# A change to a kernel

A Trainium2 kernel in raw Bass. Each change is traced through the code before it is run; then its result is given, and at the end why.

## The inputs

From the reference program:

~~~python
D_MODEL = 1024
BATCH = 1
SEQ = 2048
DEPTH = 1
DEC_BATCH = 8
DEC_SEQ = 8
PAST_LEN = 4096
PAGE_SIZE = 128
HD = 64
N_ATT_HEADS = D_MODEL // 128
ATT_WIDTH = N_ATT_HEADS * HD
MLSTM_HEADS = 4
MLSTM_WIDTH = D_MODEL - ATT_WIDTH
MLSTM_HD = MLSTM_WIDTH // MLSTM_HEADS
ROT_DIM = HD // 4
ROPE_THETA = 500000.0
DILATED = ((128, 1), (512, 4), (2048, 16))
MAX_WINDOW = 2048
BLOCK = 128
CONV_W = 4
CHUNK = 128
D_FF = 4 * D_MODEL
EPS = 1e-6
IN_SIZES = (ATT_WIDTH, ATT_WIDTH, ATT_WIDTH, 2 * MLSTM_WIDTH, MLSTM_WIDTH, MLSTM_WIDTH, 2 * MLSTM_HEADS)
IN_COLS = sum(IN_SIZES)
IN_SPLITS = tuple(int(s) for s in np.cumsum(IN_SIZES)[:-1])
kernel_name = 'dilated_swa_mlstm_hybrid_step'
_drawn_inputs = setup_inputs
def setup_inputs(seed: int = 0) -> dict:
    key = jax.random.key(seed)
    ks = jax.random.split(key, 20)
    nrm = jax.random.normal
    wb = min(MAX_WINDOW, PAST_LEN)
    f_bias = jnp.linspace(3.0, 6.0, MLSTM_HEADS, dtype=jnp.float32)[None, :] + 0.1 * nrm(ks[9], (DEPTH, MLSTM_HEADS))
    i_bias = 0.1 * nrm(ks[10], (DEPTH, MLSTM_HEADS))
    return {
        'x_prompt': nrm(ks[0], (BATCH, SEQ, D_MODEL), jnp.float32),
        'x_sample': nrm(ks[1], (DEC_BATCH, DEC_SEQ, D_MODEL), jnp.float32),
        'cache_win_k': nrm(ks[2], (DEPTH, DEC_BATCH, wb, N_ATT_HEADS, HD), jnp.float32),
        'cache_win_v': nrm(ks[3], (DEPTH, DEC_BATCH, wb, N_ATT_HEADS, HD), jnp.float32),
        'state_conv': nrm(ks[4], (DEPTH, DEC_BATCH, CONV_W - 1, 2 * MLSTM_WIDTH), jnp.float32),
        'state_C': 0.2 * nrm(ks[5], (DEPTH, DEC_BATCH, MLSTM_HEADS, MLSTM_HD, MLSTM_HD), jnp.float32),
        'state_n': 0.2 * nrm(ks[6], (DEPTH, DEC_BATCH, MLSTM_HEADS, MLSTM_HD), jnp.float32),
        'state_m': jax.random.uniform(ks[7], (DEPTH, DEC_BATCH, MLSTM_HEADS), jnp.float32, 0.0, 4.0),
        'norm1_g': 1.0 + 0.01 * nrm(ks[8], (DEPTH, D_MODEL)),
        'w_in': nrm(ks[11], (DEPTH, D_MODEL, IN_COLS)) * D_MODEL ** -0.5,
        'b_gate': jnp.concatenate([i_bias, f_bias], axis=-1),
        'w_conv': nrm(ks[12], (DEPTH, CONV_W, 2 * MLSTM_WIDTH)) * CONV_W ** -0.5,
        'b_conv': 0.01 * nrm(ks[13], (DEPTH, 2 * MLSTM_WIDTH)),
        'mh_norm_g': 1.0 + 0.01 * nrm(ks[14], (DEPTH, MLSTM_WIDTH)),
        'w_out': nrm(ks[15], (DEPTH, D_MODEL, D_MODEL)) * D_MODEL ** -0.5,
        'norm2_g': 1.0 + 0.01 * nrm(ks[16], (DEPTH, D_MODEL)),
        'w_up': nrm(ks[17], (DEPTH, D_MODEL, D_FF)) * D_MODEL ** -0.5,
        'w_down': nrm(ks[18], (DEPTH, D_FF, D_MODEL)) * D_FF ** -0.5,
        'norm_f_g': 1.0 + 0.01 * nrm(ks[19], (D_MODEL,)),
    }
def setup_inputs(seed=0):
    import zlib
    import numpy as np
    out = dict(_drawn_inputs(seed))
    spreads = {}
    factors = {'norm1_g': 2.942,
     'mh_norm_g': 45.689,
     'norm2_g': 32.355,
     'norm_f_g': 32.677,
     'b_conv': 8.0}
    for name, (base, spread) in spreads.items():
        noise = np.random.default_rng([zlib.crc32(name.encode()), seed]).standard_normal(out[name].shape)
        drawn = base * np.exp(spread * noise) if base else spread * noise
        out[name] = __import__('jax').numpy.asarray(drawn.astype(out[name].dtype))
    for name, factor in factors.items():
        out[name] = (out[name] * factor).astype(out[name].dtype)
    return out
~~~

## The kernel

This version passes the check below. Parts that the changes do not touch are left out, as marked.

~~~python
import numpy as np
import concourse.bass as bass
from concourse import mybir
from contextlib import ExitStack
F32 = mybir.dt.float32
F32R = mybir.dt.float32r
BF16 = mybir.dt.bfloat16
ALU = mybir.AluOpType
ACT = mybir.ActivationFunctionType
AX = mybir.AxisListType
P = 128
D = 1024
KC = D // P
SEQ = 2048
DEC_B, DEC_T = 8, 8
# ... lines 16 to 19 left out
H, HD = 8, 64
# ... lines 21 to 38 left out
class Chain:
    def __init__(self, eng, sem):
        self.eng, self.sem, self.n, self.moved = eng, sem, 0, 0
    def mark(self, ins):
        ins.then_inc(self.sem, 1)
        self.n += 1
    def wait(self):
        self.eng.wait_ge(self.sem, self.n + self.moved)
    def link(self, ins):
        self.mark(ins)
        self.wait()
    def loop(self, trips, per):
        return _ChainLoop(self, trips, per)
class _ChainLoop:
    def __init__(self, chain, trips, per):
        self.chain, self.trips, self.per = chain, trips, per
# ... lines 55 to 58 left out
        self.chain.moved = i * self.per
# ... lines 60 to 63 left out
        self.chain.n = self.start + self.trips * self.per
        self.chain.moved = 0
        return self.fori.__exit__(*e)
class Norm:
    def __init__(self, nc, sem, tag, rows_of, xb, xn, small, gain, hi, lo, tr, ident):
        self.nc, self.rows_of, self.xb, self.xn, self.small, self.gain = nc, rows_of, xb, xn, small, gain
        self.hi, self.lo, self.tr, self.ident = hi, lo, tr, ident
        self.x_in = [sem(f"{tag}_x_in{s}") for s in range(2)]
        self.ssq, self.var, self.root, self.xn_ready, self.turned, self.hi_ready, self.lo_ready = (
            sem(f"{tag}_{n}") for n in ("ssq", "var", "root", "xn", "turned", "hi", "lo"))
    def load(self, sp, T, s, first):
        if not first:
            sp.wait_ge(self.xn_ready, T - 1)
        sp.dma_start(self.xb[:, s], self.rows_of(T)).then_inc(self.x_in[s], 16)
# ... lines 78 to 128 left out
    def sync_group(self, sp, n, between=None):
# ... lines 130 to 164 left out
    def pe_group(self, pe, n, after=None):
# ... lines 166 to 169 left out
def split_products(nc, out, pairs, last_inc=None, before=None, part=None):
    n = len(pairs)
    for k in part or range(n):
        ah, al, bh, bl = pairs[k]
        if before:
            before(k)
        nc.tensor.matmul(out, ah, bh, start=(k == 0), stop=False)
        nc.tensor.matmul(out, ah, bl, start=False, stop=False)
        ins = nc.tensor.matmul(out, al, bh, start=False, stop=(k == n - 1))
    if last_inc is not None and k == n - 1:
        ins.then_inc(last_inc, 1)
    return ins
# ... lines 182 to 188 left out
        ins = nc.tensor.matmul(out, a, bl, start=False, stop=(k == n - 1))
# ... lines 190 to 192 left out
def project(K):
    nc, sem = K.nc, K.sem
    GT0, GN = (0, 8), (8, 9)
    SPLIT = 8 * P
    W = KC * 512
    RAW_AT = 3 * W + 2 * D
    ACC_AT = RAW_AT + 2 * (4 + SPLIT)
    with ExitStack() as ctx:
        def sb(name, shape, dt=F32):
            return ctx.enter_context(nc.sbuf_tensor("p1_" + name, shape, dt))
# ... lines 203 to 207 left out
        w_hi = [sb("w_hi0", [P, KC, 512], F32R), front("w_hi1", W, [P, KC, 512], F32R)]
        w_lo = [sb("w_lo0", [P, KC, 512], F32R), front("w_lo1", 2 * W, [P, KC, 512], F32R)]
# ... lines 210 to 235 left out
        bank = [ctx.enter_context(nc.psum_tensor(f"p1_bank{i}", [P, 512], F32)) for i in range(8)]
        ident = K.ident
        wq_in, wt_in, hi_half, lo_half = sem("p1_wq_in"), sem("p1_wt_in"), sem("p1_hi_half"), sem("p1_lo_half")
        gain_in = sem("p1_gain_in")
        const_in, hi_ready, lo_ready = sem("p1_const_in"), sem("p1_w_hi"), sem("p1_w_lo")
# ... lines 241 to 249 left out
        xv = K.x.rearrange("(t p) d -> t p d", p=P)
# ... lines 251 to 330 left out
        def _(pool):
# ... lines 332 to 335 left out
            def lo(E, dst, hi, src):
                pool.wait_ge(hi_ready, E + 1)
                nc.gpsimd.tensor_tensor(dst, src, hi.bitcast(F32), ALU.subtract).then_inc(lo_ready, 1)
# ... lines 339 to 511 left out
        def _(dve):
# ... lines 513 to 515 left out
            def lo_first(g):
                dve.wait_ge(lo_ready, 13 * g + 8)
                for e, (rounded, split) in enumerate(((hi_half, lo_half), (hi_ready, lo_ready))):
                    dve.wait_ge(rounded, (5 * g + 1, 13 * g + 9)[e])
                    k = slice(4 * e, 4 * e + 4)
                    v.tensor_tensor(w_lo[0][:, k], w_raw[:, k], w_hi[0][:, k].bitcast(F32), ALU.subtract).then_inc(split, 1)
# ... lines 522 to 550 left out
            def tile_out(g, b, j, t, kind):
# ... lines 552 to 560 left out
                st = stage[:, slot].rearrange("p (h d) -> p h d", h=H)
# ... lines 562 to 625 left out
        def _(pe):
            pe.wait_ge(K.ident_ready, K.ident_value)
            def gates(g, q, part=None):
                at, w = GC[g][q], GW[g][q]
                stacked_products(nc, bank[GB[q]][0:LO_AT + 8, 0:w],
                                 [(wg[:, k], hT_hi[:, k, at:at + w], hT_lo[:, k, at:at + w]) for k in range(KC)],
                                 gate_mm, part=part)
# ... lines 633 to 662 left out
            def tokens(g, b, j, turn=False):
                n = GN[g]
                for t in range(n):
# ... lines 666 to 672 left out
                    def split(k):
                        if t == 0 and k in (0, 4):
                            pe.wait_ge((lo_half, lo_ready)[k // 4], b + (5 * g + 1, 13 * g + 9)[k // 4])
# ... lines 676 to 731 left out
        self.K, self.bank = K, bank
# ... lines 733 to 756 left out
        K, s, t = self.K, self.s, self.t
# ... lines 758 to 763 left out
        K, nc, s, t = self.K, self.K.nc, self.s, self.t
# ... lines 765 to 772 left out
        K, nc, s = self.K, self.K.nc, self.s
# ... lines 774 to 781 left out
        K, nc, s, t = self.K, self.K.nc, self.s, self.t
# ... lines 783 to 792 left out
        K, nc, s, t = self.K, self.K.nc, self.s, self.t
# ... lines 794 to 811 left out
        own = self.own = Chain(act, s["act_step"])
# ... lines 813 to 816 left out
        A, s, t, own = self.K.nc.scalar.activation, self.s, self.t, self.own
# ... lines 818 to 822 left out
        own.mark(A(self.WTI, self.MP, ACT.Exp, bias=self.NGT))
# ... lines 824 to 826 left out
        chain = self.chain = Chain(dve, s["own"])
# ... lines 828 to 834 left out
        s, chain = self.s, self.chain
# ... lines 836 to 840 left out
        s, t, chain = self.s, self.t, self.chain
# ... lines 842 to 851 left out
        K, s, RP = self.K, self.s, self.RP
# ... lines 853 to 920 left out
def mix_prompt(K):
    nc, sem = K.nc, K.sem
    HW = HD + 2
# ... lines 924 to 926 left out
    with ExitStack() as ctx:
        def sb(name, shape, dt=F32):
            return ctx.enter_context(nc.sbuf_tensor("mx_" + name, shape, dt))
# ... lines 930 to 942 left out
        part = [front(f"part{a}", 2, H, HW) for a in range(3)]
# ... lines 944 to 1126 left out
        def _(act):
# ... lines 1128 to 1142 left out
            def weights(m):
                act.wait_ge(s["arg"], m + 1)
                if m:
                    after(act, T.taken["S", m - 1, 0])
                for h in range(MH):
                    ins = A(wm[:, h], arg[:, h], ACT.Exp, bias=K.tab_p[:, 0, MH * m + h:MH * m + h + 1])
                ins.then_inc(s["wm"], 1)
# ... lines 1150 to 1224 left out
                    taken_out(v.tensor_tensor(scT[:], rot[T.bank(("S", m, 0))][:].rearrange("p (h t) -> p h t", h=MH), wm[:], ALU.mult))
# ... lines 1226 to 1273 left out
                    taken_out(v.tensor_copy(probsT[:, g % 2, 512:1024], rot[T.bank(("pt", g, 1))][:]))
# ... lines 1275 to 1281 left out
        def _(pe):
# ... lines 1283 to 1310 left out
            def turn(g):
                for i in range(2):
                    pe.wait_ge(s["exps"], 2 * g + i + 1)
                    group = ("pt", g, i)
                    out = open_group(group)
                    for k in range(4):
                        ins = tp(out[:, P * k:P * (k + 1)], probs[:, g % 2, 512 * i + P * k:512 * i + P * (k + 1)], K.ident[:])
                    made(ins)
# ... lines 1319 to 1371 left out
class OutHead:
    def __init__(self, K):
        place, sem = K.place, K.sem
        self.K = K
        self.w_hi = place("out_w_hi", 0, [P, KC, D], F32R)
        at = REC_AT
        self.w_raw = place("out_w_raw", at, [P, KC, D])
        self.w_lo = place("out_w_lo", at, [P, KC, D], F32R)
        self.pt = [place("out_pt0", at + 8192, [P, 3, H, HD + 2]), place("out_pt1", SHARED_AT, [P, 3, H, HD + 2])]
        ma0, mb0 = place("out_ma0", at + 9776, [P, AW]), place("out_mb0", at + 10288, [P, AW])
        self.st = place("out_st", at + 10800, [P, 2, 8, 3, H])
# ... lines 1383 to 1385 left out
        self.ma, self.mb = (ma0, ma1), (mb0, mb1)
        self.xt = [place(f"out_xt{q}", at + 512 + D * q, [P, D]) for q in range(3)]
        self.prod = place("out_prod", at + 3584, [P, 3, H, HD])
        self.mT_hi = place("out_mT_hi", at + 5120, [P, 2, KC, P], F32R)
        self.mT_lo = place("out_mT_lo", at + 7168, [P, 2, KC, P], F32R)
        self.xn = place("out_xn", at + 9216, [P, D])
        self.small = place("out_small", at + 10240, [P, 8])
        self.prod_first = place("out_prod_first", TOP, [P, 3, H, HD])
        self.xg = place("out_xg", TOP + 17408, [P, D])
        self.w_in = [sem(f"out_w_in{q}") for q in range(4)]
        self.w_hi_ready = [sem(f"out_w_hi{q}") for q in range(4)]
# ... lines 1397 to 1408 stand in the diff
    def rest(self, eng, engine, q):
        eng.wait_ge(self.w_hi_ready[q], 1)
        engine.tensor_tensor(self.w_lo[:, 2 * q:2 * q + 2], self.w_raw[:, 2 * q:2 * q + 2],
                             self.w_hi[:, 2 * q:2 * q + 2].bitcast(F32), ALU.subtract).then_inc(self.w_lo_ready[q], 1)
    def exp(self, act, t):
        act.wait_ge(self.shifted, t + 1)
        S = self.st[:, t % 2]
        self.K.nc.scalar.activation(S[:, 1], S[:, 1], ACT.Exp).then_inc(self.exps, 1)
    def shift(self, dve, chain, t):
        v, p = self.K.nc.vector, t % 2
        neg, S = self.pt[p][:, :, :, HD + 1], self.st[:, p]
        dve.wait_ge(self.tile_in[p], 32 * (t // 2) + 32)
# ... lines 1421 to 1436 stand in the diff
        chain.link(ins)
        chain.link(v.tensor_tensor(prod[:, 0], prod[:, 0], prod[:, 1], ALU.add))
        v.tensor_tensor(self.ma[p][:].rearrange("p (h d) -> p h d", h=H), prod[:, 0], prod[:, 2],
                        ALU.add).then_inc(self.mixed, 1)
        dve.wait_ge(self.mixed, t + 1)
class MlpHead:
    def __init__(self, K):
        place, sem = K.place, K.sem
# ... lines 1445 to 1483 left out
class Turns:
# ... lines 1485 to 1500 left out
    def turned(self, kind, b, i):
# ... lines 1502 to 1517 left out
def mix_sample(K):
    nc, sem = K.nc, K.sem
# ... lines 1520 to 1524 left out
    with ExitStack() as ctx:
        def sb(name, shape, dt=F32):
            return ctx.enter_context(nc.sbuf_tensor("sm_" + name, shape, dt))
        O = K.out
# ... lines 1529 to 1550 left out
        st = sb("st", [P, 2, 8])
# ... lines 1552 to 1561 left out
        hh = knew[:].rearrange("p (h d) -> p h d", h=MH)
        sq = qs[:].rearrange("p (h d) -> p h d", h=MH)
# ... lines 1564 to 1570 stand in the diff
            "hb_ready", "fin", "rows_out", "turned", "copied_a", "copied_d", "scores", "masked", "maxed", "exps", "inverse",
            "summed", "o_ready", "vnew_in", "kwm", "n_turned", "n_rows")}
# ... lines 1573 to 1575 left out
        block = ctx.enter_context(nc.Block(no_gpsimd_drain=True))
# ... lines 1577 to 1579 left out
        DC = [[part[i:i + 3] for i in range(0, 16, 3)] for part in DC]
# ... lines 1581 to 1583 left out
        def _(sp):
# ... lines 1585 to 1606 left out
            for b in range(DEC_B - 1):
                if b + 2 < DEC_B:
                    sp.wait_ge(s["turned"], T.turned("k", b, 11))
                    load_k(b + 2)
                if b == 5:
# ... lines 1612 to 1614 left out
                    for q in range(2):
                        O.load_w(sp, q)
# ... lines 1617 to 1632 stand in the diff
                sp.dma_start(K.mix[S0:S0 + NS, HD * h:HD * (h + 1)].rearrange("(b t) d -> t b d", t=DEC_T),
                             osb[r:r + DEC_T, :, HD * e:HD * (e + 1)]).then_inc(K.mix_out, 16)
            sp.wait_ge(s["rows_out"], 32)
        @block.gpsimd
        def _(pool):
            g = nc.gpsimd
            own = Chain(pool, s["pool_own"])
# ... lines 1640 to 1657 left out
            pool.wait_ge(s["turned"], T.turned("k", 6, 11))
            for q in range(3):
                pool.wait_ge(O.w_in[q], 16)
                g.tensor_copy(O.w_hi[:, 2 * q:2 * q + 2], O.w_raw[:, 2 * q:2 * q + 2]).then_inc(O.w_hi_ready[q], 1)
# ... lines 1662 to 1665 left out
        def _(act):
# ... lines 1667 to 1669 left out
            def keys(b):
                for x in range(0, 12, 2):
                    n = 3 * b + x // 4
                    act.wait_ge(s["turned"], T.turned("k", b, x))
                    if x % 4 == 0 and n >= 2:
                        act.wait_ge(s["scores"], 4 * ((n - 2) // 3) + (n - 2) % 3 + 1)
                    A(kT[:, n % 2, :, P * (x % 4):P * (x % 4 + 1)], bank[T.bank("k", b, x)][:].rearrange("p (h c) -> p h c", h=PAIRS),
                      ACT.Copy).then_inc(s["copied_a"], 1)
            def exps(b):
                p = b % 2
                act.wait_ge(s["maxed"], b + 1)
                A(pr[:, p], pr[:, p], ACT.Exp, bias=st[:, p, 4:5], accum_out=st[:, p, 5:6]).then_inc(s["exps"], 1)
            def probs(b):
                for i in (0, 2):
                    act.wait_ge(s["turned"], T.turned("p", b, i))
                    if i == 0 and b:
                        act.wait_ge(s["summed"], b)
                    A(pT[:, 4 * i:4 * i + 4], bank[T.bank("p", b, i)][:].rearrange("p (x r) -> p x r", x=4),
                      ACT.Copy).then_inc(s["copied_a"], 1)
            act.wait_ge(s["turned"], T.turned("q", 0, 0))
# ... lines 1690 to 1704 left out
            for e in range(2):
                ins = A(num[:, 2 * e:2 * e + 2], bank[ML[e]][0:NS, 0:2 * VW].rearrange("p (h c) -> p h c", h=2), ACT.Copy)
# ... lines 1707 to 1710 left out
            for b in range(2, DEC_B):
                keys(b)
                probs(b - 1)
                exps(b)
                if b == 2:
# ... lines 1716 to 1724 stand in the diff
            chain = Chain(dve, s["own"])
            def bc(ap, w):
                return ap.rearrange("p (h a) -> p h a", a=1).broadcast_to([NS, MH, w])
            def keys(b, ci):
                for x in (4 * ci + 1, 4 * ci + 3):
                    n = 3 * b + ci
                    dve.wait_ge(s["turned"], T.turned("k", b, x))
# ... lines 1732 to 1735 left out
            def masked(b, c):
# ... lines 1737 to 1739 left out
                if c == 0 and b >= 2:
                    dve.wait_ge(s["turned"], T.turned("p", b - 2, 3))
                table = mask[:, 512 * c:512 * (c + 1)] if c < 3 else mask_new[:, b]
                v.tensor_tensor_reduce(pr[:, p, 512 * c:512 * c + w], bank[SC[n % 2]][:, 0:w], table, 1.0, 2 * NEG,
                                       ALU.add, ALU.max, st[:, p, c:c + 1]).then_inc(s["masked"], 1)
            def maxed(b):
                p = b % 2
                dve.wait_ge(s["masked"], 4 * b + 4)
                v.reduce_max(st[:, p, 4:5], st[:, p, 0:4], AX.X, negate=True).then_inc(s["maxed"], 1)
# ... lines 1749 to 1756 left out
            def probs(b):
                for i in (1, 3):
                    dve.wait_ge(s["turned"], T.turned("p", b, i))
                    if i == 1 and b:
                        dve.wait_ge(s["summed"], b)
# ... lines 1762 to 1766 left out
            def second_half(b, between=None):
                p = b % 2
                probs(b)
                if between:
                    between()
                dve.wait_ge(s["exps"], b + 1)
                v.reciprocal(st[:, p, 6:7], st[:, p, 5:6]).then_inc(s["inverse"], 1)
                dve.wait_ge(s["summed"], b + 1)
                dve.wait_ge(s["inverse"], b + 1)
                v.tensor_scalar(osb[:, b], bank[PV][:, 0:2 * HD], st[:, p, 6:7], None, ALU.mult).then_inc(s["o_ready"], 1)
# ... lines 1777 to 1792 left out
            dve.wait_ge(s["turned"], T.turned("new", 0, 0))
# ... lines 1794 to 1834 left out
            v.tensor_tensor(obs[:], hh.rearrange("p h d -> p (h d)"), obs[:], ALU.mult).then_inc(s["hb_ready"], 1)
            dve.wait_ge(s["n_turned"], 1)
# ... lines 1837 to 1850 stand in the diff
            ident = K.ident
# ... lines 1852 to 1855 left out
            def keys(b, ci):
                p = b % 2
                for x in range(4 * ci, 4 * ci + 4):
# ... lines 1859 to 1861 left out
                    ins.then_inc(s["turned"], 1)
# ... lines 1863 to 1883 left out
            def second_half(b):
                p = b % 2
                pe.wait_ge(s["exps"], b + 1)
                for i in range(4):
                    dst = open_group("p", b, i)
                    if i < 3:
                        for k in range(4):
                            x = 4 * i + k
                            ins = tp(dst[:, P * k:P * (k + 1)], pr[:, p, P * x:P * (x + 1)], ident[:])
                    else:
                        ins = mm(dst[0:NS, 0:P], pr[:, p, OLD:KEYS], ident[:], start=True, stop=True)
                    ins.then_inc(s["turned"], 1)
                pe.wait_ge(v_in[p], 32 * (b // 2 + 1))
                if b == 0:
                    pe.wait_ge(s["vnew_in"], 16)
                else:
                    pe.wait_ge(s["o_ready"], b)
                after(pe, T.out("p", b, 2))
                after(pe, T.out("p", b, 3))
                for x in range(KT):
                    w = rows(x)
                    for c in range(PAIRS):
                        ins = mm(bank[PV][QW * c:QW * (c + 1), 0:2 * HD], pT[0:w, x, QW * c:QW * (c + 1)],
                                 vin[p][:, x, P * c:P * (c + 1)] if x < 12 else vnew[:, P * c:P * (c + 1)],
                                 start=(x == 0), stop=(x == KT - 1))
                ins.then_inc(s["summed"], 1)
# ... lines 1910 to 1918 left out
            for kind, src in (("q", qs), ("new", knew)):
                for c in range(PAIRS):
                    ins = tp(bank[T.bank(kind, 0, 0)][:, NS * c:NS * (c + 1)], src[:, c * P:(c + 1) * P], ident[0:NS, 0:NS])
                ins.then_inc(s["turned"], 1)
            tp(bank[ML[0]][:, 0:BH], n32[:], ident[0:BH, 0:BH]).then_inc(s["pe_ml"], 1)
# ... lines 1924 to 1951 left out
            second_half(1)
# ... lines 1953 to 1955 left out
            tp(bank[ML[0]][0:BH, 0:MD], Cs[:, :, MD:VW].rearrange("p e a -> p (e a)"), ident[:])
            tp(bank[ML[0]][0:MH, MD:2 * MD], K.C[:, :, MD:VW].rearrange("p h a -> p (h a)"), ident[:]).then_inc(s["n_turned"], 1)
            second_half(2)
            for b in range(4, DEC_B):
# ... lines 1960 to 1965 stand in the diff
    HEAD = 6
# ... lines 1967 to 1989 stand in the diff
                if t + 2 < NP:
                    O.load(sp, t + 2)
                if t + 2 == NP:
                    sp.wait_ge(K.mix_out, 16 * H)
                    sp.dma_start(O.ma[0][0:NS], K.mix[SEQ:NT, 0:AW]).then_inc(rows_in, 16)
                    sp.dma_start(O.mb[0][0:NS], K.mix[SEQ:NT, AW:D]).then_inc(rows_in, 16)
                if 1 <= t and t + 2 <= NP:
                    if t - 1 < HEAD:
# ... lines 1998 to 2004 stand in the diff
        @block.gpsimd
        def _(pool):
            g = nc.gpsimd
            pool.wait_ge(gain_in, 16)
            for n in range(HEAD):
                pool.wait_ge(added, 2 * n + 2)
                if n:
                    pool.wait_ge(scaled, n)
                g.tensor_tensor(xg[:], xt[n % 3][:], M.gain2[:], ALU.mult).then_inc(gained, 1)
            pool.wait_ge(M.wu_hi_ready, 1)
            g.tensor_tensor(M.wu_lo0[:], M.wu_raw[:], M.wu_hi0[:].bitcast(F32), ALU.subtract).then_inc(M.wu_lo_ready, 1)
        @block.scalar
        def _(act):
            A = nc.scalar.activation
            nc.scalar.preload_act_table_set(LN_EXP)
            def hi(t):
                p, w = t % 2, width(t)
                act.wait_ge(turned, t + 1)
                if t >= 2:
                    act.wait_ge(prod_mm, 2 * t - 2)
                for e in range(2):
                    ins = A(O.mT_hi[:, p, 4 * e:4 * e + 4, 0:w],
                            bank[2 * p + e][:].rearrange("p (k c) -> p k c", k=4)[:, :, 0:w], ACT.Copy)
                ins.then_inc(hi_ready, 1)
            def store(t):
                act.wait_ge(added, 2 * t + 2)
                act.dma_start(K.x2[t * P:(t + 1) * P, :], xt[t % 3][:]).then_inc(x2_out[t % 3], 16)
            def norm_hi(n):
                p = (n + 1) % 2
                act.wait_ge(n_turned, n + 1)
                for e in range(2):
# ... lines 2036 to 2043 stand in the diff
                    act.wait_ge(added, 2 * n + 2)
                    if n:
                        act.wait_ge(n_turned, n)
                    A(xn[:], xt[n % 3][:], ACT.Square, accum_out=small[:, 0:1]).then_inc(ssq, 1)
# ... lines 2048 to 2051 left out
                if 0 <= t - 1 < HEAD:
                    n = t - 1
                    act.wait_ge(var, n + 1)
                    A(small[:, 2:3], small[:, 1:2], ACT.Ln).then_inc(root, 1)
                    act.wait_ge(root, 2 * n + 1)
# ... lines 2057 to 2063 stand in the diff
                    act.wait_ge(newton, n + 1)
                    act.wait_ge(gained, n + 1)
                    A(xn[:], xg[:], ACT.Copy, scale=small[:, 7:8]).then_inc(scaled, 1)
                if t == HEAD + 5:
                    act.wait_ge(M.wu_in, 16)
                    A(M.wu_hi0[:], M.wu_raw[:], ACT.Copy).then_inc(M.wu_hi_ready, 1)
        @block.vector
        def _(dve):
# ... lines 2072 to 2074 left out
            def lo(t):
                p, w = t % 2, width(t)
                dve.wait_ge(hi_ready, t + 1)
                for e in range(2):
                    dst = O.mT_lo[:, p, 4 * e:4 * e + 4, 0:P] if t < NP else O.mT_hi[:, p, 4 * e:4 * e + 4, NS:2 * NS]
                    ins = v.tensor_tensor(dst,
                                          bank[2 * p + e][:].rearrange("p (k c) -> p k c", k=4)[:, :, 0:w],
                                          O.mT_hi[:, p, 4 * e:4 * e + 4, 0:w].bitcast(F32), ALU.subtract)
                ins.then_inc(lo_ready, 1)
            def add(t):
                rows, x = width(t), xt[t % 3]
                dve.wait_ge(x_in[t % 3], 16 * (t // 3) + 16)
                for e in range(2):
                    dve.wait_ge(prod_mm, 2 * t + e + 1)
                    v.tensor_tensor(x[0:rows, 512 * e:512 * e + 512], x[0:rows, 512 * e:512 * e + 512],
                                    bank[4 + 2 * (t % 2) + e][0:rows, :], ALU.add).then_inc(added, 1)
            def add_last():
                x, part = xt[NP % 3], slice(0, NS)
                dve.wait_ge(x_in[NP % 3], 16 * (NP // 3) + 16)
                for e in range(2):
                    dve.wait_ge(prod_mm, 2 * NP + e + 1)
                    cols, ps = slice(512 * e, 512 * e + 512), bank[4 + 2 * (NP % 2) + e]
                    chain.link(v.tensor_tensor(x[part, cols], x[part, cols], ps[0:NS, :], ALU.add))
                    v.tensor_tensor(x[part, cols], x[part, cols], ps[NS:2 * NS, :], ALU.add).then_inc(added, 1)
            def norm_lo(n):
                p = (n + 1) % 2
                dve.wait_ge(n_hi, n + 1)
                for e in range(2):
                    ins = v.tensor_tensor(M.hT_lo[:, 4 * e:4 * e + 4, P * n:P * (n + 1)],
                                          bank[2 * p + e][:].rearrange("p (k c) -> p k c", k=4),
                                          M.hT_hi[:, 4 * e:4 * e + 4, P * n:P * (n + 1)].bitcast(F32), ALU.subtract)
                ins.then_inc(n_lo, 1)
            def inverse_root(n):
                q = small
                dve.wait_ge(root, 2 * n + 2)
                chain.link(v.tensor_scalar(q[:, 5:6], q[:, 3:4], q[:, 3:4], q[:, 1:2], ALU.mult, ALU.mult))
                chain.link(v.tensor_scalar(q[:, 6:7], q[:, 5:6], -0.5, 1.5, ALU.mult, ALU.add))
# ... lines 2112 to 2121 stand in the diff
                elif t - 1 == NP:
                    add_last()
                if t + 2 < NP:
                    O.shift(dve, chain, t + 2)
# ... lines 2126 to 2130 left out
                if 0 <= t - 1 < HEAD:
# ... lines 2132 to 2138 stand in the diff
            def turn(t):
                p, w = t % 2, width(t)
                if t < NP:
                    pe.wait_ge(O.mixed, t + 1)
                else:
                    pe.wait_ge(rows_in, 32)
                if t >= 2:
                    pe.wait_ge(lo_ready, t - 1)
                if 0 <= t - 3 < HEAD:
                    pe.wait_ge(n_lo, t - 2)
                for k in range(KC):
                    m = (O.ma if k < 4 else O.mb)[p]
                    ins = nc.tensor.transpose(bank[2 * p + k // 4][:, (k % 4) * P:(k % 4) * P + w],
                                              m[0:w, (k % 4) * P:(k % 4 + 1) * P], K.ident[0:w, 0:w])
                ins.then_inc(turned, 1)
            def norm_turn(n):
                p = (n + 1) % 2
                pe.wait_ge(scaled, n + 1)
                pe.wait_ge(lo_ready, n + 2)
                for k in range(KC):
                    ins = nc.tensor.transpose(bank[2 * p + k // 4][:, (k % 4) * P:(k % 4 + 1) * P],
                                              xn[:, k * P:(k + 1) * P], K.ident[:])
# ... lines 2161 to 2169 stand in the diff
                    pe.wait_ge(added, 2 * t + e - 3)
                if t == NP:
                    stacked_products(nc, bank[4 + 2 * p + e][:],
                                     [(O.mT_hi[:, p, k], O.w_hi[:, k, 512 * e:512 * e + 512],
                                       O.w_lo[:, k, 512 * e:512 * e + 512]) for k in range(KC)], prod_mm)
# ... lines 2175 to 2183 stand in the diff
                products(t, 1)
                if 0 <= t - 1 < HEAD:
                    norm_turn(t - 1)
def mlp(K):
    nc, sem = K.nc, K.sem
# ... lines 2189 to 2191 left out
    G = len(GN)
    with ExitStack() as ctx:
        def sb(name, shape, dt=F32):
            return ctx.enter_context(nc.sbuf_tensor("mlp_" + name, shape, dt))
# ... lines 2196 to 2207 left out
        u_hi = [sb(f"u_hi{s}", [P, 2, 6 * P], F32R) for s in range(2)]
        u_lo = [sb(f"u_lo{s}", [P, 2, 6 * P], F32R) for s in range(2)]
# ... lines 2210 to 2216 stand in the diff
        up_mm, u2_ready, u_hi_ready, u_lo_ready = sem("mlp_up_mm"), sem("mlp_u2"), sem("mlp_u_hi"), sem("mlp_u_lo")
        relu_done, gain_f_in = sem("mlp_relu"), sem("mlp_gain_f_in")
        down_mm, summed, own = sem("mlp_down_mm"), sem("mlp_summed"), sem("mlp_own")
# ... lines 2220 to 2222 left out
        xv = K.x2.rearrange("(t p) d -> t p d", p=P)
        N0 = GN[0]
        x_in = [sem(f"mlp_n_x_in{p}") for p in range(2)]
        ssq, var, root, newton, gained, scaled, n_turned, n_hi, n_lo = (
            sem("mlp_n_" + n) for n in ("ssq", "var", "root", "newton", "gained", "scaled", "turned", "hi", "lo"))
        TURNS = {(14, 3): 0, (14, 5): 1, (15, 0): 2, (15, 1): 3, (15, 2): 4, (15, 3): 5}
        block = ctx.enter_context(nc.Block(no_gpsimd_drain=True))
        @block.sync
        def _(sp):
# ... lines 2232 to 2236 left out
            def load_x(T):
                if T >= 2:
                    sp.wait_ge(scaled, T - 1)
                sp.dma_start(xb[:, T % 2], xv[N0 + T]).then_inc(x_in[T % 2], 16)
# ... lines 2241 to 2287 left out
        def _(pool):
# ... lines 2289 to 2295 left out
            def split_u(g, E, s):
                w = PIECE[g]
                for k in range(4):
# ... lines 2299 to 2301 left out
                    cols = slice(w * q, end - NS if g == G - 1 and q else end)
# ... lines 2303 to 2309 left out
            for g in range(G):
                split_u(g, FB * g, 0)
                def step(f, j, up=True, down=True, u=True):
                    E = f + FB * g
# ... lines 2314 to 2335 left out
        def _(act):
# ... lines 2337 to 2348 left out
            def round_u(g, E, s, used=None):
# ... lines 2350 to 2359 left out
                for k in range(4):
# ... lines 2361 to 2364 left out
                    cols = slice(w * q, w * q + w)
# ... lines 2366 to 2423 left out
            for g in range(G):
# ... lines 2425 to 2433 left out
                def step(f, j, up=True, down=True, u=True):
                    E = f + FB * g
# ... lines 2436 to 2469 left out
        def _(dve):
# ... lines 2471 to 2495 left out
            def add_last():
                t = GN[G - 1] - 1
                dve.wait_ge(down_mm, GN[G - 1] * FB + DB[G - 1])
                for part in (slice(0, NS), slice(NS, 2 * NS)):
                    for e in range(2):
                        cols = slice(512 * e, 512 * e + 512)
# ... lines 2502 to 2585 left out
        def _(pe):
# ... lines 2587 to 2605 left out
            def down(g, f, s, turn=False):
# ... lines 2607 to 2609 left out
                for t in range(n):
                    done = n * f + (DB[g] + t)
                    if not (isinstance(f, int) and f == 0 and t < 2):
                        pe.wait_ge(summed, done - 1 if t else done)
# ... lines 2614 to 2644 left out
def mixers(K):
    with ExitStack() as ctx:
        def sb(name, shape):
            return ctx.enter_context(K.nc.sbuf_tensor("shared_" + name, shape, F32))
        K.k_first = K.place("k_first", 0, [P, 12, AW])
        K.C = sb("C", [P, MH, MD + 1])
        K.qs, K.knew = sb("qs", [NS, AW]), sb("knew", [NS, AW])
        K.mq, K.mkk = sb("mq", [P, MH, NS]), sb("mkk", [P, MH, NS])
        K.n32 = sb("n32", [DEC_B * MH, MD])
        K.state_out, K.mix_out = K.sem("state_out"), K.sem("mix_out")
        K.to_mlp = MlpHead(K)
        K.mlp_sems = K.sem_count()
        K.out = OutHead(K)
# ... lines 2658 to 2663 stand in the diff
    ("x", (ROWS, D)), ("norm1_g", (D,)), ("rot", (P, 2, TILES, 2 * ROT)), ("w_gate", (P, KC, 8)), ("b_gate", (8,)),
    ("w_conv", (P, 8, CONVW)), ("b_conv", (P, 8)), ("k_scale", (P, 8)), ("state_conv", (24, 2 * MW)),
# ... lines 2666 to 2681 left out
def hybrid_step(nc, ins, outs, debug=None):
    K = Kernel()
    K.nc, K.o = nc, outs
    K.x, K.norm1_g, K.rot, K.w_gate, K.b_gate = (ins[n] for n in ("x", "norm1_g", "rot", "w_gate", "b_gate"))
    K.w_conv, K.b_conv, K.k_scale, K.state_conv = (ins[n] for n in ("w_conv", "b_conv", "k_scale", "state_conv"))
    K.w_qk, K.w_tok, K.ins = ins["w_qk"], ins["w_tok"], ins
    K.new_conv_prompt = outs["conv_prompt"].rearrange("a b w c -> (a b w) c")
    K.new_conv_sample = outs["conv_sample"].rearrange("a b w c -> (a b w) c")
# ... lines 2690 to 2692 left out
    K.proj = dram("proj", (5, ROWS, AW))
    K.win = {KK: outs["win_k_prompt"].rearrange("a z s h d -> (a z s) (h d)"),
             VK: outs["win_v_prompt"].rearrange("a z s h d -> (a z s) (h d)")}
    K.qkt = dram("qkt", (8, P, NT))
    K.dram = dram
    K.parts = dram("parts", (3, SEQ, H * (HD + 2)))
    K.mix = dram("mix", (ROWS, D))
    K.x2 = dram("x2", (ROWS, D))
    K.gate_rows = dram("gate_rows", (2, NCH * MH, P))
    K.gate_sample = dram("gate_sample", (2, DEC_B * MH, DEC_T))
    K.ng_rows = dram("ng_rows", (NCH * MH, P))
    K.ng_sample = dram("ng_sample", (DEC_B * MH, DEC_T))
    with ExitStack() as ctx:
        stage_sems = []
# ... lines 2707 to 2713 stand in the diff
        K.wti = ctx.enter_context(nc.sbuf_tensor("wti", [P, (NCH + DEC_B) * MH], F32))
        K.ident_ready, K.ident_value = ctx.enter_context(nc.semaphore("ident_ready")), 2
        with nc.Block(no_gpsimd_drain=True) as block:
            @block.gpsimd
            def _(pool):
                nc.gpsimd.memset(K.ident[:], 0.0).then_inc(K.ident_ready, 1)
                pool.wait_ge(K.ident_ready, 1)
                nc.gpsimd.affine_select(out=K.ident[:], in_=K.ident[:], compare_op=ALU.not_equal, fill=1.0, base=0,
# ... lines 2722 to 2726 left out
        K.end_stage, K.sem_count = end_stage, lambda: len(stage_sems)
        front_at = K.front_at = -(-nc.sbuf_base // 32) * 32
        with nc.sbuf_tensor("front", [P, FRONT], F32):
# ... lines 2730 to 2737 left out
def lay_out(i):
    c = np.ascontiguousarray
    w_in = np.asarray(i["w_in"])[0]
    cols = lambda a, n: w_in[:, a:a + n].reshape(KC, P, n).transpose(1, 0, 2)
# ... lines 2742 to 2785 left out
    ins = {n: nc.dram_tensor("in_" + n, s, F32, kind="ExternalInput").ap() for n, s in INPUTS}
    outs = {n: nc.dram_tensor("out_" + n, s, F32, kind="ExternalOutput").ap() for n, s in OUTPUTS}
# ... lines 2788 to 2790 left out
~~~

## The check

Each version is built for the chip and then run in the instruction-level simulator with its race detector on. The run must end, and the outputs must be finite and agree with the reference within bounds. A version can fail by a data race, a semaphore race, a deadlock, NaN or inf, wrong values, a read of memory that it has not written, or a refusal by the build. The simulator fills memory that was never written with NaN and refuses most reads of bytes that still belong to an earlier tile.

## Change 1, to the kernel above

~~~diff
--- before.py
+++ after.py
@@ -1397,12 +1397,47 @@
         self.w_lo_ready = [sem(f"out_w_lo{q}") for q in range(4)]
         self.tile_in = [sem(f"out_tile_in{q}") for q in range(2)]
         self.shifted, self.exps, self.mixed, self.own = (sem("out_" + n) for n in ("shifted", "exps", "mixed", "own"))
+        self.x_in = [sem(f"out_x_in{q}") for q in range(3)]
+        self.turned, self.hi_ready, self.lo_ready, self.prod_mm = (
+            sem("out_" + n) for n in ("turned", "hi", "lo", "prod_mm"))
     def load_w(self, sp, q):
         sp.dma_start(self.w_raw[:, 2 * q:2 * q + 2], self.K.ins["w_out"][:, 2 * q:2 * q + 2, :]).then_inc(self.w_in[q], 16)
     def load(self, sp, t):
         K, p, rows = self.K, t % 2, slice(t * P, (t + 1) * P)
         sp.dma_start(self.pt[p][:], K.parts[:, rows, :].rearrange("a p (h c) -> p a h c", h=H)).then_inc(self.tile_in[p], 16)
         sp.dma_start(self.mb[p][:], K.mix[rows, AW:D]).then_inc(self.tile_in[p], 16)
+    def load_x(self, sp, t):
+        sp.dma_start(self.xt[t % 3][:], self.K.x[t * P:(t + 1) * P, :]).then_inc(self.x_in[t % 3], 16)
+    def turn_first(self, pe, t, bank):
+        pe.wait_ge(self.mixed, t + 1)
+        for k in range(KC):
+            m = (self.ma if k < 4 else self.mb)[t]
+            ins = self.K.nc.tensor.transpose(bank[2 * t + k // 4][:, (k % 4) * P:(k % 4 + 1) * P],
+                                             m[:, (k % 4) * P:(k % 4 + 1) * P], self.K.ident[:])
+        ins.then_inc(self.turned, 1)
+    def hi_first(self, act, t, bank):
+        act.wait_ge(self.turned, t + 1)
+        for e in range(2):
+            ins = self.K.nc.scalar.activation(self.mT_hi[:, t, 4 * e:4 * e + 4],
+                                              bank[2 * t + e][:].rearrange("p (k c) -> p k c", k=4), ACT.Copy)
+        ins.then_inc(self.hi_ready, 1)
+    def lo_first(self, dve, t, bank):
+        dve.wait_ge(self.hi_ready, t + 1)
+        for e in range(2):
+            ins = self.K.nc.vector.tensor_tensor(self.mT_lo[:, t, 4 * e:4 * e + 4],
+                                                 bank[2 * t + e][:].rearrange("p (k c) -> p k c", k=4),
+                                                 self.mT_hi[:, t, 4 * e:4 * e + 4].bitcast(F32), ALU.subtract)
+        ins.then_inc(self.lo_ready, 1)
+    def products_first(self, pe, e, bank, part):
+        cols = slice(512 * e, 512 * e + 512)
+        def split(k):
+            if e == 0 and k % 2 == 0:
+                pe.wait_ge(self.w_lo_ready[k // 2], 1)
+        if e == 0:
+            pe.wait_ge(self.lo_ready, 1)
+        split_products(self.K.nc, bank[4 + e][:],
+                       [(self.mT_hi[:, 0, k], self.mT_lo[:, 0, k], self.w_hi[:, k, cols], self.w_lo[:, k, cols])
+                        for k in range(KC)], self.prod_mm, split, part=part)
     def round(self, act, q):
         act.wait_ge(self.w_in[q], 16)
         self.K.nc.scalar.activation(self.w_hi[:, 2 * q:2 * q + 2], self.w_raw[:, 2 * q:2 * q + 2], ACT.Copy).then_inc(self.w_hi_ready[q], 1)
@@ -1421,16 +1456,22 @@
         chain.link(v.tensor_tensor(S[:, 0, 0], neg[:, 0], neg[:, 1], ALU.min))
         chain.link(v.tensor_tensor(S[:, 0, 1], S[:, 0, 0], neg[:, 2], ALU.min))
         v.tensor_tensor(S[:, 1], S[:, 0, 1:2].broadcast_to([P, 3, H]), neg, ALU.subtract).then_inc(self.shifted, 1)
-    def combine(self, dve, chain, t):
+    def weights(self, dve, chain, t):
         v, p = self.K.nc.vector, t % 2
         q, S = self.pt[p], self.st[:, p]
-        prod = self.prod if t else self.prod_first
         dve.wait_ge(self.exps, t + 1)
         chain.link(v.tensor_tensor(S[:, 3], S[:, 1], q[:, :, :, HD], ALU.mult))
         chain.link(v.tensor_tensor(S[:, 4, 0], S[:, 3, 0], S[:, 3, 1], ALU.add))
         chain.link(v.tensor_tensor(S[:, 4, 1], S[:, 4, 0], S[:, 3, 2], ALU.add))
         chain.link(v.reciprocal(S[:, 4, 2], S[:, 4, 1]))
         chain.link(v.tensor_tensor(S[:, 2], S[:, 1], S[:, 4, 2:3].broadcast_to([P, 3, H]), ALU.mult))
+    def combine(self, dve, chain, t):
+        self.weights(dve, chain, t)
+        self.blend(dve, chain, t)
+    def blend(self, dve, chain, t):
+        v, p = self.K.nc.vector, t % 2
+        q, S = self.pt[p], self.st[:, p]
+        prod = self.prod if t else self.prod_first
         for a in range(3):
             ins = v.tensor_tensor(prod[:, a], q[:, a, :, 0:HD],
                                   S[:, 2, a].rearrange("p (h d) -> p h d", d=1).broadcast_to([P, H, HD]), ALU.mult)
@@ -1564,7 +1605,7 @@
         maskS = rec("maskS", NS, NS)
         seq1 = rec("seq1", NS, DEC_B)
         sm = rec("sm", NS, 10, MH)
-        bank = [ctx.enter_context(nc.psum_tensor(f"sm_bank{i}", [P, 512], F32)) for i in range(8)]
+        bank = K.bank
         SC, PV, ML = (3, 4), 5, (6, 7)
         s = {n: sem("sm_" + n) for n in (
             "arg_in", "ml_in", "C_in", "C_out", "tab_in", "clear", "pe_ml", "act_ml", "own", "pool_own", "dC", "C_new",
@@ -1617,16 +1658,20 @@
                 if b:
                     sp.wait_ge(s["summed"], b)
                     load_v(b + 1)
+                if b == 5:
+                    for q in range(2, 4):
+                        O.load_w(sp, q)
+                    for t in range(2):
+                        O.load(sp, t)
                 if b == 3:
                     sp.wait_ge(s["hb_ready"], 1)
                     sp.dma_start(K.mix[S0:S0 + NS, AW:D], obs[:]).then_inc(s["fin"], 16)
                     sp.wait_ge(s["n_rows"], 1)
                     sp.dma_start(K.o["n_sample"][0].rearrange("b h d -> (b h) d"), n32[:]).then_inc(s["fin"], 16)
                     sp.dma_start(K.o["n_prompt"][0, 0], qs[0:MH, 0:MD]).then_inc(s["fin"], 16)
-            for q in range(2, 4):
-                O.load_w(sp, q)
-            for t in range(2):
-                O.load(sp, t)
+            sp.wait_ge(s["summed"], DEC_B - 1)
+            for t in range(3):
+                O.load_x(sp, t)
             sp.wait_ge(s["o_ready"], DEC_B)
             for h in range(H):
                 r, e = QW * (h // 2) + DEC_T * (h % 2), h % 2
@@ -1716,9 +1761,12 @@
                     act.wait_ge(s["own"], MEAN_SQUARE)
                     own.link(A(sm[:, 3], sm[:, 2], ACT.Ln))
                     own.link(A(sm[:, 4], sm[:, 3], ACT.Exp, scale=-0.5))
+            O.exp(act, 0)
             probs(DEC_B - 1)
-            O.exp(act, 0)
             O.round(act, 3)
+            O.hi_first(act, 0, bank)
+            O.exp(act, 1)
+            O.hi_first(act, 1, bank)
         @block.vector
         def _(dve):
             v = nc.vector
@@ -1837,14 +1885,19 @@
             chain.link(v.tensor_copy(n32[:], bank[ML[0]][0:BH, 0:MD]))
             v.tensor_copy(qs[0:MH, 0:MD], bank[ML[0]][0:MH, MD:2 * MD]).then_inc(s["n_rows"], 1)
             second_half(2)
+            O.chain = Chain(dve, O.own)
+            def first_weights():
+                O.shift(dve, O.chain, 0)
+                O.weights(dve, O.chain, 0)
             for b in range(4, DEC_B):
                 first_half(b)
-                second_half(b - 1)
-            O.chain = Chain(dve, O.own)
-            def first_tile():
-                O.shift(dve, O.chain, 0)
-                O.combine(dve, O.chain, 0)
-            second_half(DEC_B - 1, first_tile)
+                second_half(b - 1, first_weights if b == DEC_B - 1 else None)
+            second_half(DEC_B - 1, lambda: O.blend(dve, O.chain, 0))
+            O.shift(dve, O.chain, 1)
+            O.lo_first(dve, 0, bank)
+            O.rest(dve, v, 3)
+            O.combine(dve, O.chain, 1)
+            O.lo_first(dve, 1, bank)
         @block.tensor
         def _(pe):
             mm, tp = nc.tensor.matmul, nc.tensor.transpose
@@ -1960,6 +2013,12 @@
                 first_half(b)
                 second_half(b - 1)
             second_half(DEC_B - 1)
+            O.turn_first(pe, 0, bank)
+            O.products_first(pe, 0, bank, range(KC))
+            pe.wait_ge(s["o_ready"], DEC_B)
+            O.products_first(pe, 1, bank, range(4))
+            O.turn_first(pe, 1, bank)
+            O.products_first(pe, 1, bank, range(4, KC))
 def project_out(K):
     nc, sem = K.nc, K.sem
     NP = SEQ // P
@@ -1967,23 +2026,18 @@
     with ExitStack() as ctx:
         O, M = K.out, K.to_mlp
         xt, xn, small, xg = O.xt, O.xn, O.small, O.xg
-        bank = [ctx.enter_context(nc.psum_tensor(f"out_bank{i}", [P, 512], F32)) for i in range(8)]
-        x_in = [sem(f"out_x_in{q}") for q in range(3)]
+        bank = K.bank
+        x_in = O.x_in
         rows_in = sem("out_rows_in")
         x2_out = M.x2_out
-        turned, hi_ready, lo_ready, prod_mm, added = (sem("out_" + n) for n in ("turned", "hi", "lo", "prod_mm", "added"))
+        turned, hi_ready, lo_ready, prod_mm, added = O.turned, O.hi_ready, O.lo_ready, O.prod_mm, sem("out_added")
         gain_in, ssq, var, root, newton, gained, scaled, n_turned, n_hi, n_lo = (
             sem("out_n_" + n) for n in ("gain_in", "ssq", "var", "root", "newton", "gained", "scaled", "turned", "hi", "lo"))
         block = ctx.enter_context(nc.Block(no_gpsimd_drain=True))
-        xv = K.x.rearrange("(t p) d -> t p d", p=P)
         def width(t):
             return P if t < NP else NS
         @block.sync
         def _(sp):
-            def load_x(t):
-                sp.dma_start(xt[t % 3][:], xv[t]).then_inc(x_in[t % 3], 16)
-            for t in range(3):
-                load_x(t)
             sp.dma_start(M.gain2[:], K.ins["norm2_g"].partition_broadcast(P)).then_inc(gain_in, 16)
             for t in range(NP + 1):
                 sp.wait_ge(turned, t + 1)
@@ -1998,7 +2052,7 @@
                         sp.wait_ge(ssq, t)
                         sp.wait_ge(gained, t)
                     sp.wait_ge(x2_out[(t - 1) % 3], 16 * ((t - 1) // 3 + 1))
-                    load_x(t + 2)
+                    O.load_x(sp, t + 2)
                 if t == HEAD + 3:
                     sp.wait_ge(scaled, HEAD)
                     sp.dma_start(M.wu_raw[:], K.ins["w_up"][0]).then_inc(M.wu_in, 16)
@@ -2036,8 +2090,6 @@
                     ins = A(M.hT_hi[:, 4 * e:4 * e + 4, P * n:P * (n + 1)],
                             bank[2 * p + e][:].rearrange("p (k c) -> p k c", k=4), ACT.Copy)
                 ins.then_inc(n_hi, 1)
-            hi(0)
-            O.exp(act, 1)
             for t in range(NP + 2):
                 if 0 <= t - 1 < HEAD:
                     n = t - 1
@@ -2057,7 +2109,7 @@
                     A(small[:, 3:4], small[:, 2:3], ACT.Exp, scale=-0.5).then_inc(root, 1)
                 if t + 2 < NP:
                     O.exp(act, t + 2)
-                if t + 1 <= NP:
+                if 2 <= t + 1 <= NP:
                     hi(t + 1)
                 if 0 <= t - 1 < HEAD:
                     n = t - 1
@@ -2112,10 +2164,6 @@
                 if n:
                     dve.wait_ge(scaled, n)
                 v.tensor_scalar(q[:, 7:8], q[:, 6:7], q[:, 3:4], None, ALU.mult).then_inc(newton, 1)
-            O.rest(dve, v, 3)
-            lo(0)
-            O.shift(dve, chain, 1)
-            O.combine(dve, chain, 1)
             for t in range(NP + 2):
                 if 0 <= t - 1 < NP:
                     add(t - 1)
@@ -2132,7 +2180,7 @@
                     inverse_root(t - 1)
                 if t + 2 < NP:
                     O.combine(dve, chain, t + 2)
-                if t + 1 <= NP:
+                if 2 <= t + 1 <= NP:
                     lo(t + 1)
         @block.tensor
         def _(pe):
@@ -2161,9 +2209,6 @@
                 ins.then_inc(n_turned, 1)
             def products(t, e):
                 p, w = t % 2, width(t)
-                def split(k):
-                    if t == 0 and k % 2 == 0:
-                        pe.wait_ge(O.w_lo_ready[k // 2], 1)
                 if e == 0:
                     pe.wait_ge(lo_ready, t + 1)
                 if t >= 2:
@@ -2175,9 +2220,8 @@
                     return
                 split_products(nc, bank[4 + 2 * p + e][0:w, :],
                                [(O.mT_hi[:, p, k, 0:w], O.mT_lo[:, p, k, 0:w], O.w_hi[:, k, 512 * e:512 * e + 512],
-                                 O.w_lo[:, k, 512 * e:512 * e + 512]) for k in range(KC)], prod_mm, split)
-            turn(0)
-            for t in range(NP + 1):
+                                 O.w_lo[:, k, 512 * e:512 * e + 512]) for k in range(KC)], prod_mm)
+            for t in range(1, NP + 1):
                 products(t, 0)
                 if t + 1 <= NP:
                     turn(t + 1)
@@ -2210,7 +2254,7 @@
         acc = sb("acc", [P, 6, D])
         fin = sb("fin", [P, 8, 6])
         assert nc.sbuf_base <= K.front_at + 4 * TOP
-        bank = [ctx.enter_context(nc.psum_tensor(f"mlp_bank{i}", [P, 512], F32)) for i in range(8)]
+        bank = K.bank
         acc_in, y_out, copied = sem("mlp_acc_in"), sem("mlp_y_out"), sem("mlp_copied")
         wu_in, wu_hi_ready, wu_lo_ready = M.wu_in, M.wu_hi_ready, M.wu_lo_ready
         wd_in, wd_hi_ready, wd_lo_ready = sem("mlp_wd_in"), sem("mlp_wd_hi"), sem("mlp_wd_lo")
@@ -2658,6 +2702,7 @@
         kept = K.sem_count()
         mix_prompt(K)
         K.end_stage(kept)
+        K.bank = [K.ctx.enter_context(K.nc.psum_tensor(f"bank{i}", [P, 512], F32)) for i in range(8)]
         mix_sample(K)
         K.end_stage(kept)
 INPUTS = [
@@ -2707,7 +2752,7 @@
         def sem(name):
             stage_sems.append(nc.alloc_semaphore(name=name))
             return stage_sems[-1]
-        K.sem = sem
+        K.sem, K.ctx = sem, ctx
         K.ident = ctx.enter_context(nc.sbuf_tensor("ident", [P, P], F32))
         K.tab_p = ctx.enter_context(nc.sbuf_tensor("tab_p", [P, 4, NCH * MH], F32))
         K.tab_s = ctx.enter_context(nc.sbuf_tensor("tab_s", [NS, 4, MH], F32))
~~~

### Trace

1. Hunks in order.
- OutHead init: `x_in[0..2]`, `turned`, `hi_ready`, `lo_ready`, `prod_mm` are now allocated here, before `kept`.
- New methods: `load_x` (xt), `turn_first` (banks 2t, 2t+1), `hi_first` (mT_hi), `lo_first` (mT_lo), `products_first` (banks 4+e).
- `combine` is split into `weights` and `blend`.
- mix_sample takes `K.bank`.
- SP: `load_w` 2, 3 and `O.load` 0, 1 move into b == 5; three `load_x` follow `summed >= 7`.
- ACT: `O.exp(act, 0)` moves before `probs(7)`; `hi_first` 0, `exp` 1, `hi_first` 1 added.
- DVE: shift and weights of tile 0 inside `second_half(6)`, blend inside `second_half(7)`, then shift 1, `lo_first` 0, `rest` 3, combine 1, `lo_first` 1.
- PE: turns and products of tile 0, turn of tile 1.
- project_out: shared banks and semaphores, prologues removed, loops start later.
- mlp, mixers, hybrid_step: `K.bank` allocated once on `K.ctx`.

2. Names and build. `K.ctx` is set before `mixers` runs; `K.bank` is allocated after mix_prompt's ExitStack has closed, so eight banks suffice. Semaphores move rather than multiply. `xv` in project_out had only `load_x` as a printed user. GpSimd gets no PSUM operand. Each `lo_first` op has one PSUM input. Nothing here is refused.

3. Deadlock from moving `O.exp(act, 0)`? ACT order: b=7: `keys(7)`, `probs(6)`, `exps(7)`, then `exp(0)` waiting on `shifted >= 1`. DVE order: `first_half(7)`, `probs(6)`, `shift(0)` (needs `tile_in[0] >= 32`), `weights(0)` (needs `O.exps >= 1`). ACT's `exps(7)` needs `maxed >= 8`; `maxed` sits in DVE's `first_half`, whose body is left out. SP issues `O.load` at b=5 after `summed >= 5`, which PE reaches earlier. PE `second_half(6)` needs copies of probs(6), both issued before the new waits. PE `second_half(7)` needs `exps >= 8`, before `exp(0)` on ACT, and `o_ready >= 7`, which DVE gives after `weights(0)`; that needs only `exp(0)`, which needs only `shift(0)`. ACT `probs(7)` comes after. The chain has no cycle.

4. Tail order. DVE: blend 0 gives `mixed` 1; PE `turn_first(0)` gives `turned` 1; ACT `round(3)`, `hi_first(0)` gives `hi_ready` 1; DVE `shift(1)`, `lo_first(0)` gives `lo_ready` 1, `rest(3)` needs `w_hi_ready[3]` from `round`. PE `products_first(0)` waits `lo_ready >= 1` and `w_lo_ready[0..3]` at k = 0, 2, 4, 6. ACT `exp(1)` needs `shifted` 2, given before `lo_first(0)`. `combine(1)` gives `mixed` 2, `turn_first(1)` `turned` 2, then `hi_ready` 2, `lo_ready` 2. `prod_mm` reaches 2: the part `range(4)` ends at k=3 with no increment, `range(4, KC)` ends at k=7. project_out then starts with `products(1, 0)` waiting `lo_ready >= 2`, `turn(2)` waiting `mixed >= 3` and giving 3, `add(0)` waiting `prod_mm` 1 and 2. Counts match.

5. Split accumulation in bank 5. `start=(k == 0)` fires once; `turn_first(1)` between the parts writes banks 2 and 3. The Trainium skill, PSUM — Partial Sum Buffer, confines the clearing of written-bits to the bank holding the output, so the group in bank 5 survives.

6. Bank 5 is `PV`, read by DVE in `second_half(7)`. `pe.wait_ge(s["o_ready"], DEC_B)` stands before `products_first(pe, 1, ...)` and closes it.

7. Bank 4 is `SC[1]`, last read by DVE `masked(7, c)`. PE waited `exps >= 8` in `second_half(7)`, behind `maxed >= 8`, behind `masked >= 32`. Bank 3 (`SC[0]`) is ordered by the same chain.

8. Banks 0, 1, 2 rotate for turns; are the probs(7) copies done before `turn_first(0)`? PE ran `after(pe, T.out("p", b, 2))` and `after(pe, T.out("p", b, 3))` in `second_half(7)`. Group 2 is ACT's last copy, group 3 DVE's last, counted on `copied_a` and the DVE copy semaphore, so earlier copies are covered too. ACT and DVE reads of one bank: `lo_first` waits on `hi_ready`. In project_out `turn(2)` waits `lo_ready >= 1`, `norm_turn(0)` `lo_ready >= 2`. Ordered.

9. SBUF aliasing of the moved accesses. `xt`, `prod`, `mT_hi`, `mT_lo` are placed by hand from an `at` redefined in lines 1383 to 1385, left out. These buffers were formerly touched only after the stage end, and `prod_first` at `TOP` exists so that tile 0 could blend inside mix_sample. Hence `prod` and its neighbours likely overlay mix_sample data. `pt1` is at `SHARED_AT`; `K.k_first` at offset 0 shares with `w_hi`. The guards of the new accesses:
- `load_x` after `summed >= 7`: PE `second_half(6)` done, so all K turns, all scores (first_half(7) precedes it) and V of batch 6 are read. Still live: `vin[1]`, `vnew`, `pr[:, 1]`, `pT`, `st`, `osb`.
- `mT_hi`, `mT_lo`, `prod` (blend 1): written after `turned >= 1`, which follows `summed` 8 on PE. Only `osb` (SP DMA read) and `st` stay live.
Which bytes lie under `xt` is not printed; `summed >= 7` fits an overlay on `vin[0]` or K buffers.

10. The loads moved to b=5. Before, `load_w` 2, 3 and `O.load` 0, 1 came after the b=6 trip, that is after `summed >= 6`. Now they come after `summed >= 5`. At b=5 SP has waited `turned("k", 5, 11)`; at b=6 `b + 2 < DEC_B` is false, so no further K wait is lost. The lost wait is `summed >= 6`: PE `second_half(5)`, and through PE program order first_half(6). `w_raw[:, 4:8]` and `pt0` lie in `REC_AT`, the region of the `rec` buffers (maskS, seq1, sm), used by the mLSTM part that ends near `second_half(2)`. `w_raw[:, 0:4]` is already loaded at b=5 behind waits in lines 1612 to 1614, left out; those same waits precede the moved loads. DMA reads of results (`hb_ready`, `fin`) were issued at b=3. `pt1` at `SHARED_AT` may cover `K.C`, `qs`, `knew`, and the outgoing DMAs of `qs` and `n32` signal `fin`; whether 1612 to 1614 wait on `fin` is unseen. The old position had no printed wait on `fin` between b=5 and the loads either, so any such wait stands at or before those lines. `knew` and `qs` serve as mLSTM scratch (`hh`, `sq`), finished before `hb_ready`, waited at b=3. No printed line shows a reader in batch 5 or 6 of these bytes.

11. Same-engine neighbours. On DVE, `blend` reads `S[:, 2]` after the last `chain.link` of `weights`. `rest(3)` subtracts in place, as before. `O.st` is separate from `st`. On ACT `exp(1)` works on `st[:, 1]` of O, guarded by `shifted` 2. In project_out, `O.load(sp, 2)` follows `turned >= 1` and `hi(2)` waits `prod_mm >= 2`; both hold after the stage end. DRAM `K.mix[rows, AW:D]` and `K.parts` come from mix_prompt, already ended.

12. Weighing. Counts, bank ownership and accumulation close on printed lines. The riskiest printed access is the product into bank 5 over `PV`, closed by `pe.wait_ge(s["o_ready"], DEC_B)`. The remaining risk is aliasing of `xt`, `pt`, `ma1`/`mb1` with live mix_sample buffers, decided by placements left out, which would surface as a data race; bank 0 to 2 assignment in `Turns` is also unseen. On the printed lines the version is forecast to pass.

Verdict before the run: it passes the check (chance of passing: 62 in 100).

### Result

The version passed the check. It also gave the right result on a Trainium2 chip.

## Why change 1 passed

A near version read memory that it had not written, or went out of bounds:

~~~text
RuntimeError: Attempt to read data for psum tensor out_bank4 (id: 27) accessed memory that's potentially conflicting with
  - sm_bank4 (line 1608, 
~~~

From that version to this one:

~~~diff
--- before.py
+++ after.py
@@ -1606,5 +1606,5 @@
         seq1 = rec("seq1", NS, DEC_B)
         sm = rec("sm", NS, 10, MH)
-        bank = [ctx.enter_context(nc.psum_tensor(f"sm_bank{i}", [P, 512], F32)) for i in range(8)]
+        bank = K.bank
         SC, PV, ML = (3, 4), 5, (6, 7)
         s = {n: sem("sm_" + n) for n in (
@@ -2027,5 +2027,5 @@
         O, M = K.out, K.to_mlp
         xt, xn, small, xg = O.xt, O.xn, O.small, O.xg
-        bank = [ctx.enter_context(nc.psum_tensor(f"out_bank{i}", [P, 512], F32)) for i in range(8)]
+        bank = K.bank
         x_in = O.x_in
         rows_in = sem("out_rows_in")
@@ -2255,5 +2255,5 @@
         fin = sb("fin", [P, 8, 6])
         assert nc.sbuf_base <= K.front_at + 4 * TOP
-        bank = [ctx.enter_context(nc.psum_tensor(f"mlp_bank{i}", [P, 512], F32)) for i in range(8)]
+        bank = K.bank
         acc_in, y_out, copied = sem("mlp_acc_in"), sem("mlp_y_out"), sem("mlp_copied")
         wu_in, wu_hi_ready, wu_lo_ready = M.wu_in, M.wu_hi_ready, M.wu_lo_ready
@@ -2703,4 +2703,5 @@
         mix_prompt(K)
         K.end_stage(kept)
+        K.bank = [K.ctx.enter_context(K.nc.psum_tensor(f"bank{i}", [P, 512], F32)) for i in range(8)]
         mix_sample(K)
         K.end_stage(kept)
@@ -2752,5 +2753,5 @@
             stage_sems.append(nc.alloc_semaphore(name=name))
             return stage_sems[-1]
-        K.sem = sem
+        K.sem, K.ctx = sem, ctx
         K.ident = ctx.enter_context(nc.sbuf_tensor("ident", [P, P], F32))
         K.tab_p = ctx.enter_context(nc.sbuf_tensor("tab_p", [P, 4, NCH * MH], F32))
~~~

The change carries a live result across a stage boundary in PSUM. `products_first` writes tile 0's products into `bank[4 + e]` at the tail of mix_sample, and nothing reads them out there. The first reader is `add(0)` in project_out, at `bank[4 + 2 * (t % 2) + e]`, after `prod_mm` reaches 1 and 2.

In the earlier passing kernel, `products(0, e)` and `add(0)` both ran inside project_out on `out_bank{i}`, so writer and reader had one tensor.

The near version kept the per-stage allocations. The write went to `sm_bank4`, and the read came under `out_bank4`, which no instruction had yet written. The message names that pair: a read of `out_bank4` "potentially conflicting with sm_bank4". It does not name the instruction; the first printed read of bank 4 in project_out is `add(0)` with e = 0, and the first write to it there, `products(2, 0)`, waits for that read through `added`. The rule comes from the message and the check: most reads of bytes still belonging to an earlier tensor are refused.

The passing version allocates `K.bank` once on `K.ctx`, before `mix_sample(K)`, and both stages take `bank = K.bank`. Writer and reader then share one tensor at one address. No chip result is shown for the near version; it would depend on both allocations landing on the same banks.

The trace in hindsight. The forecast was right, though the decisive line was not weighed: step 2 treated `K.bank` only as a space question, and step 4 matched `add(0)` to `prod_mm` 1 and 2 without asking under which tensor name banks 4 and 5 are read. Step 12 named the `o_ready` wait, a real guard but not the one the near version tested. Steps 3, 8, 9 and 10 rested on left-out lines (`first_half`, the bank assignment in `Turns`, the placements, the waits at b == 5), and step 9 guessed the overlays. The run with the race detector settles those aliasing doubts for the simulator; the right result on the chip agrees.

To carry over. When a change moves a matmul into an earlier stage and leaves the reader of its PSUM result in a later one, check that both stages use the same PSUM tensor and that its allocation outlives the first stage; matching semaphore counts do not cover this.
